# Program-order engine set of the hybrid step kernel, and the decay-segment arithmetic of its SSD prompt scan

A Trainium2 kernel in Tile, reviewed for correctness before it was run.

## The reference

~~~python
import math
import jax, jax.numpy as jnp
from jax import lax
import numpy as np
D_MODEL = 1024
BATCH = 1
SEQ = 1024
DEPTH = 1
DEC_BATCH = 8
DEC_SEQ = 4
PAST_LEN = 8192
PAGE_SIZE = 128
D_MIX = 2 * D_MODEL
POOL_WIDTH = D_MIX // 4
POOL_WINDOWS = (2, 4, 8, 16)
POOL_GROUPS = len(POOL_WINDOWS)
POOL_GDIM = POOL_WIDTH // POOL_GROUPS
POOL_BUF = max(POOL_WINDOWS) - 1
SSD_WIDTH = D_MIX // 2
SSD_HEAD_DIM = 64
SSD_HEADS = SSD_WIDTH // SSD_HEAD_DIM
SSD_GROUPS = 2
SSD_HPG = SSD_HEADS // SSD_GROUPS
SSD_STATE = 128
SSD_CHUNK = 128
SSD_GN = SSD_GROUPS * SSD_STATE
SSD_CONV_DIM = SSD_WIDTH + 2 * SSD_GN
CONV_WIDTH = 4
LRU_WIDTH = D_MIX // 4
LRU_HEADS = 8
LRU_HDIM = LRU_WIDTH // LRU_HEADS
LRU_C = 8.0
N_MEM = 256
MEM_HEADS = 4
MEM_HDIM = D_MODEL // MEM_HEADS
D_FF = -(-8 * D_MODEL // (3 * 256)) * 256
EPS = 1e-6
OFF_POOL = 0
OFF_Z = OFF_POOL + POOL_WIDTH
OFF_XBC = OFF_Z + SSD_WIDTH
OFF_DT = OFF_XBC + SSD_CONV_DIM
OFF_GATE = OFF_DT + SSD_HEADS
OFF_LRU = OFF_GATE + LRU_WIDTH
N_IN = OFF_LRU + LRU_WIDTH
kernel_name = "hybrid_pool_ssd_rglru_memxattn_step"
F32 = jnp.float32
def rmsnorm(x, g):
    xf = x.astype(F32)
    var = jnp.mean(xf * xf, axis=-1, keepdims=True)
    return (xf * lax.rsqrt(var + EPS) * g.astype(F32)).astype(x.dtype)
def causal_dwconv(x, buf, w, b):
    L = x.shape[1]
    xp = jnp.concatenate([buf.astype(x.dtype), x], axis=1)
    y = b
    for k in range(CONV_WIDTH):
        y = y + w[k] * xp[:, k:k + L]
    return y, xp[:, -(CONV_WIDTH - 1):]
def pool_mixer(u, buf, pos0, w_grp, scale):
    B, L, _ = u.shape
    up = jnp.concatenate([buf.astype(u.dtype), u], axis=1).astype(F32)
    cs = jnp.pad(jnp.cumsum(up, axis=1), ((0, 0), (1, 0), (0, 0)))
    end = cs[:, POOL_BUF + 1:]
    pos = pos0 + jnp.arange(L)
    outs = []
    for g, w in enumerate(POOL_WINDOWS):
        sl = slice(g * POOL_GDIM, (g + 1) * POOL_GDIM)
        start = cs[:, POOL_BUF + 1 - w:POOL_BUF + 1 - w + L, sl]
        cnt = jnp.minimum(pos + 1, w).astype(F32)[None, :, None]
        outs.append((end[..., sl] - start) / cnt)
    pooled = jnp.concatenate(outs, axis=-1) - up[:, POOL_BUF:]
    pooled = pooled.reshape(B, L, POOL_GROUPS, POOL_GDIM)
    y = jnp.einsum('blgc,gcd->blgd', pooled, w_grp.astype(F32)).reshape(B, L, POOL_WIDTH)
    y = y * scale.astype(F32)
    return y.astype(u.dtype), up[:, -POOL_BUF:].astype(u.dtype)
def ssd_mixer(z, xbc, dt_raw, conv_buf, h0, conv_w, conv_b, dt_bias, a_log, d_skip, norm_g):
    B, L, _ = z.shape
    G, K, P, N = SSD_GROUPS, SSD_HPG, SSD_HEAD_DIM, SSD_STATE
    xbc, new_conv = causal_dwconv(xbc, conv_buf, conv_w, conv_b)
    xbc = jax.nn.silu(xbc).astype(F32)
    xs = xbc[..., :SSD_WIDTH].reshape(B, L, G, K, P)
    Bm = xbc[..., SSD_WIDTH:SSD_WIDTH + SSD_GN].reshape(B, L, G, N)
    Cm = xbc[..., SSD_WIDTH + SSD_GN:].reshape(B, L, G, N)
    dt = jax.nn.softplus(dt_raw.astype(F32) + dt_bias.astype(F32)).reshape(B, L, G, K)
    A = -jnp.exp(a_log.astype(F32)).reshape(G, K)
    Q = min(SSD_CHUNK, L)
    nC = -(-L // Q)
    pad = nC * Q - L
    def chunk(t):
        t = jnp.pad(t, ((0, 0), (0, pad)) + ((0, 0),) * (t.ndim - 2))
        return t.reshape((B, nC, Q) + t.shape[2:])
    xs, Bm, Cm, dt = chunk(xs), chunk(Bm), chunk(Cm), chunk(dt)
    acs = jnp.cumsum(dt * A, axis=2)
    xdt = xs * dt[..., None]
    acs_t = jnp.einsum('bcqgk->bcgkq', acs)
    seg = acs_t[..., :, None] - acs_t[..., None, :]
    mask = jnp.tril(jnp.ones((Q, Q), dtype=bool))
    Lmat = jnp.where(mask, jnp.exp(jnp.where(mask, seg, 0.0)), 0.0)
    CB = jnp.einsum('bclgn,bcsgn->bcgls', Cm, Bm)
    y_diag = jnp.einsum('bcgls,bcgkls,bcsgkp->bclgkp', CB, Lmat, xdt)
    decay_st = jnp.exp(acs[:, :, -1:] - acs)
    states = jnp.einsum('bcsgn,bcsgk,bcsgkp->bcgkpn', Bm, decay_st, xdt)
    chunk_decay = jnp.exp(acs[:, :, -1])
    def step(h, inp):
        st, dec = inp
        return h * dec[..., None, None] + st, h
    h_init = h0.astype(F32).reshape(B, G, K, P, N)
    hT, starts = lax.scan(step, h_init, (jnp.moveaxis(states, 1, 0), jnp.moveaxis(chunk_decay, 1, 0)))
    starts = jnp.moveaxis(starts, 0, 1)
    y_off = jnp.einsum('bclgn,bcgkpn,bclgk->bclgkp', Cm, starts, jnp.exp(acs))
    y = y_diag + y_off + xs * d_skip.astype(F32).reshape(G, K)[..., None]
    y = y.reshape(B, nC * Q, SSD_WIDTH)[:, :L]
    y = rmsnorm(y * jax.nn.silu(z.astype(F32)), norm_g)
    return y.astype(z.dtype), new_conv, hT.reshape(B, SSD_HEADS, P, N).astype(z.dtype)
def rglru_mixer(gate_in, xr, conv_buf, h0, pos0, conv_w, conv_b, wa, ba, wx, bx, lam):
    B, L, _ = xr.shape
    xc, new_conv = causal_dwconv(xr, conv_buf, conv_w, conv_b)
    xf = xc.astype(F32)
    xh = xf.reshape(B, L, LRU_HEADS, LRU_HDIM)
    r = jax.nn.sigmoid(jnp.einsum('blhi,hij->blhj', xh, wa.astype(F32)) + ba.astype(F32)).reshape(B, L, LRU_WIDTH)
    i = jax.nn.sigmoid(jnp.einsum('blhi,hij->blhj', xh, wx.astype(F32)) + bx.astype(F32)).reshape(B, L, LRU_WIDTH)
    log_a = -LRU_C * r * jax.nn.softplus(-lam.astype(F32))
    a = jnp.exp(log_a)
    pos = pos0 + jnp.arange(L)
    mult = jnp.where((pos == 0)[None, :, None], 1.0, jnp.sqrt(-jnp.expm1(2.0 * log_a)))
    b_in = mult * i * xf
    b_in = b_in.at[:, 0].add(a[:, 0] * h0.astype(F32))
    def comb(lhs, rhs):
        a1, b1 = lhs
        a2, b2 = rhs
        return a1 * a2, a2 * b1 + b2
    _, h = lax.associative_scan(comb, (a, b_in), axis=1)
    y = h * jax.nn.gelu(gate_in.astype(F32))
    return y.astype(xr.dtype), new_conv, h[:, -1].astype(xr.dtype)
def mem_attention(u, k, v, wq, wo):
    B, L, _ = u.shape
    q = (u @ wq).reshape(B, L, MEM_HEADS, MEM_HDIM)
    s = jnp.einsum('blhd,bmhd->bhlm', q, k).astype(F32) * (MEM_HDIM ** -0.5)
    p = jax.nn.softmax(s, axis=-1).astype(v.dtype)
    o = jnp.einsum('bhlm,bmhd->blhd', p, v).reshape(B, L, D_MODEL)
    return o @ wo
def run_trunk(x, pos0, pool_s, sconv_s, ssd_s, lconv_s, lru_s, mem_k, mem_v, W):
    h = x
    n_pool, n_sconv, n_ssd, n_lconv, n_lru = [], [], [], [], []
    for l in range(DEPTH):
        u = rmsnorm(h, W['norm_mix'][l])
        proj = jnp.einsum('bld,de->ble', u, W['w_in'][l])
        ya, s1 = pool_mixer(proj[..., OFF_POOL:OFF_Z], pool_s[l], pos0, W['pool_w'][l], W['pool_scale'][l])
        yb, s2, s3 = ssd_mixer(proj[..., OFF_Z:OFF_XBC], proj[..., OFF_XBC:OFF_DT], proj[..., OFF_DT:OFF_GATE],
                               sconv_s[l], ssd_s[l], W['ssd_conv_w'][l], W['ssd_conv_b'][l], W['ssd_dt_bias'][l],
                               W['ssd_a_log'][l], W['ssd_d'][l], W['ssd_norm'][l])
        yc, s4, s5 = rglru_mixer(proj[..., OFF_GATE:OFF_LRU], proj[..., OFF_LRU:N_IN], lconv_s[l], lru_s[l], pos0,
                                 W['lru_conv_w'][l], W['lru_conv_b'][l], W['lru_wa'][l], W['lru_ba'][l],
                                 W['lru_wx'][l], W['lru_bx'][l], W['lru_lambda'][l])
        h = h + jnp.concatenate([ya, yb, yc], axis=-1) @ W['w_out'][l]
        h = h + mem_attention(rmsnorm(h, W['norm_mem'][l]), mem_k[l], mem_v[l], W['w_mem_q'][l], W['w_mem_o'][l])
        u = rmsnorm(h, W['norm_ffn'][l])
        h = h + (jax.nn.silu(u @ W['w_ffn_gate'][l]) * (u @ W['w_ffn_up'][l])) @ W['w_ffn_down'][l]
        n_pool.append(s1); n_sconv.append(s2); n_ssd.append(s3); n_lconv.append(s4); n_lru.append(s5)
    y = rmsnorm(h, W['norm_final'])
    return (y, jnp.stack(n_pool), jnp.stack(n_sconv), jnp.stack(n_ssd), jnp.stack(n_lconv), jnp.stack(n_lru))
def setup_inputs(seed: int = 0) -> dict:
    key = jax.random.key(seed)
    ks = iter(jax.random.split(key, 64))
    def nrm(shape, scale=1.0):
        return jax.random.normal(next(ks), shape, F32) * scale
    def gain(shape):
        return 1.0 + nrm(shape, 0.02)
    dt0 = jnp.exp(jax.random.uniform(next(ks), (DEPTH, SSD_HEADS), F32, math.log(1e-3), math.log(1e-1)))
    base = jax.random.uniform(next(ks), (DEPTH, LRU_WIDTH), F32, 0.9, 0.999) ** (1.0 / LRU_C)
    return {
        "x_prompt": nrm((BATCH, SEQ, D_MODEL)),
        "x_sample": nrm((DEC_BATCH, DEC_SEQ, D_MODEL)),
        "mem_prompt": nrm((BATCH, N_MEM, D_MODEL)),
        "state_pool": nrm((DEPTH, DEC_BATCH, POOL_BUF, POOL_WIDTH)),
        "state_ssd_conv": nrm((DEPTH, DEC_BATCH, CONV_WIDTH - 1, SSD_CONV_DIM)),
        "state_ssd": nrm((DEPTH, DEC_BATCH, SSD_HEADS, SSD_HEAD_DIM, SSD_STATE), 0.1),
        "state_lru_conv": nrm((DEPTH, DEC_BATCH, CONV_WIDTH - 1, LRU_WIDTH)),
        "state_lru": nrm((DEPTH, DEC_BATCH, LRU_WIDTH)),
        "cache_mem_k": nrm((DEPTH, DEC_BATCH, N_MEM, MEM_HEADS, MEM_HDIM)),
        "cache_mem_v": nrm((DEPTH, DEC_BATCH, N_MEM, MEM_HEADS, MEM_HDIM)),
        "norm_mix": gain((DEPTH, D_MODEL)),
        "w_in": nrm((DEPTH, D_MODEL, N_IN), D_MODEL ** -0.5),
        "pool_w": nrm((DEPTH, POOL_GROUPS, POOL_GDIM, POOL_GDIM), POOL_GDIM ** -0.5),
        "pool_scale": gain((DEPTH, POOL_WIDTH)),
        "ssd_conv_w": nrm((DEPTH, CONV_WIDTH, SSD_CONV_DIM), CONV_WIDTH ** -0.5),
        "ssd_conv_b": nrm((DEPTH, SSD_CONV_DIM), 0.01),
        "ssd_dt_bias": dt0 + jnp.log(-jnp.expm1(-dt0)),
        "ssd_a_log": jnp.log(jax.random.uniform(next(ks), (DEPTH, SSD_HEADS), F32, 1.0, 16.0)),
        "ssd_d": gain((DEPTH, SSD_HEADS)),
        "ssd_norm": gain((DEPTH, SSD_WIDTH)),
        "lru_conv_w": nrm((DEPTH, CONV_WIDTH, LRU_WIDTH), CONV_WIDTH ** -0.5),
        "lru_conv_b": nrm((DEPTH, LRU_WIDTH), 0.01),
        "lru_wa": nrm((DEPTH, LRU_HEADS, LRU_HDIM, LRU_HDIM), LRU_HDIM ** -0.5),
        "lru_ba": nrm((DEPTH, LRU_HEADS, LRU_HDIM), 0.01),
        "lru_wx": nrm((DEPTH, LRU_HEADS, LRU_HDIM, LRU_HDIM), LRU_HDIM ** -0.5),
        "lru_bx": nrm((DEPTH, LRU_HEADS, LRU_HDIM), 0.01),
        "lru_lambda": jnp.log(base / (1.0 - base)),
        "w_out": nrm((DEPTH, D_MIX, D_MODEL), D_MIX ** -0.5),
        "norm_mem": gain((DEPTH, D_MODEL)),
        "w_mem_q": nrm((DEPTH, D_MODEL, D_MODEL), D_MODEL ** -0.5),
        "w_mem_k": nrm((DEPTH, D_MODEL, D_MODEL), D_MODEL ** -0.5),
        "w_mem_v": nrm((DEPTH, D_MODEL, D_MODEL), D_MODEL ** -0.5),
        "w_mem_o": nrm((DEPTH, D_MODEL, D_MODEL), D_MODEL ** -0.5),
        "norm_ffn": gain((DEPTH, D_MODEL)),
        "w_ffn_gate": nrm((DEPTH, D_MODEL, D_FF), D_MODEL ** -0.5),
        "w_ffn_up": nrm((DEPTH, D_MODEL, D_FF), D_MODEL ** -0.5),
        "w_ffn_down": nrm((DEPTH, D_FF, D_MODEL), D_FF ** -0.5),
        "norm_final": gain((D_MODEL,)),
    }
def reference(x_prompt, x_sample, mem_prompt, state_pool, state_ssd_conv, state_ssd, state_lru_conv, state_lru,
              cache_mem_k, cache_mem_v, norm_mix, w_in, pool_w, pool_scale, ssd_conv_w, ssd_conv_b, ssd_dt_bias,
              ssd_a_log, ssd_d, ssd_norm, lru_conv_w, lru_conv_b, lru_wa, lru_ba, lru_wx, lru_bx, lru_lambda,
              w_out, norm_mem, w_mem_q, w_mem_k, w_mem_v, w_mem_o, norm_ffn, w_ffn_gate, w_ffn_up, w_ffn_down,
              norm_final):
    W = dict(norm_mix=norm_mix, w_in=w_in, pool_w=pool_w, pool_scale=pool_scale, ssd_conv_w=ssd_conv_w,
             ssd_conv_b=ssd_conv_b, ssd_dt_bias=ssd_dt_bias, ssd_a_log=ssd_a_log, ssd_d=ssd_d, ssd_norm=ssd_norm,
             lru_conv_w=lru_conv_w, lru_conv_b=lru_conv_b, lru_wa=lru_wa, lru_ba=lru_ba, lru_wx=lru_wx,
             lru_bx=lru_bx, lru_lambda=lru_lambda, w_out=w_out, norm_mem=norm_mem, w_mem_q=w_mem_q,
             w_mem_o=w_mem_o, norm_ffn=norm_ffn, w_ffn_gate=w_ffn_gate, w_ffn_up=w_ffn_up,
             w_ffn_down=w_ffn_down, norm_final=norm_final)
    dt = x_prompt.dtype
    p_mem_k = jnp.einsum('bmd,lde->lbme', mem_prompt, w_mem_k).reshape(DEPTH, BATCH, N_MEM, MEM_HEADS, MEM_HDIM)
    p_mem_v = jnp.einsum('bmd,lde->lbme', mem_prompt, w_mem_v).reshape(DEPTH, BATCH, N_MEM, MEM_HEADS, MEM_HDIM)
    z_pool = jnp.zeros((DEPTH, BATCH, POOL_BUF, POOL_WIDTH), dt)
    z_sconv = jnp.zeros((DEPTH, BATCH, CONV_WIDTH - 1, SSD_CONV_DIM), dt)
    z_ssd = jnp.zeros((DEPTH, BATCH, SSD_HEADS, SSD_HEAD_DIM, SSD_STATE), dt)
    z_lconv = jnp.zeros((DEPTH, BATCH, CONV_WIDTH - 1, LRU_WIDTH), dt)
    z_lru = jnp.zeros((DEPTH, BATCH, LRU_WIDTH), dt)
    y_prompt, p_pool, p_sconv, p_ssd, p_lconv, p_lru = run_trunk(
        x_prompt, 0, z_pool, z_sconv, z_ssd, z_lconv, z_lru, p_mem_k, p_mem_v, W)
    y_sample, s_pool, s_sconv, s_ssd, s_lconv, s_lru = run_trunk(
        x_sample, PAST_LEN, state_pool, state_ssd_conv, state_ssd, state_lru_conv, state_lru,
        cache_mem_k, cache_mem_v, W)
    return (y_prompt, y_sample, p_pool, p_sconv, p_ssd, p_lconv, p_lru, p_mem_k, p_mem_v,
            s_pool, s_sconv, s_ssd, s_lconv, s_lru)
_first_inputs = setup_inputs
def setup_inputs(seed=0):
    import zlib
    import numpy as np
    out = dict(_first_inputs(seed))
    spreads = {}
    factors = {'pool_scale': 8.0,
     'ssd_conv_b': 3.544,
     'ssd_d': 7.522,
     'ssd_norm': 4.805,
     'lru_ba': 8.0,
     'lru_bx': 8.0,
     'norm_mem': 8.0,
     'norm_ffn': 4.798,
     'norm_final': 2.726}
    for name, (base, spread) in spreads.items():
        noise = np.random.default_rng([zlib.crc32(name.encode()), seed]).standard_normal(out[name].shape)
        drawn = base * np.exp(spread * noise) if base else spread * noise
        out[name] = __import__('jax').numpy.asarray(drawn.astype(out[name].dtype))
    for name, factor in factors.items():
        out[name] = (out[name] * factor).astype(out[name].dtype)
    return out
_narrow_inputs = setup_inputs
def setup_inputs(seed=0):
    out = dict(_narrow_inputs(seed))
    wider = {'pool_scale': 3.07, 'ssd_d': 3.74, 'norm_mem': 4.81, 'norm_final': 3.06}
    for name, times in wider.items():
        mean = out[name].mean()
        out[name] = (mean + times * (out[name] - mean)).astype(out[name].dtype)
    return out
_drawn_inputs = setup_inputs
def setup_inputs(seed=0):
    import zlib
    import numpy as np
    out = dict(_drawn_inputs(seed))
    spreads = {}
    factors = {}
    for name, (base, spread) in spreads.items():
        noise = np.random.default_rng([zlib.crc32(name.encode()), seed]).standard_normal(out[name].shape)
        drawn = base * np.exp(spread * noise) if base else spread * noise
        out[name] = __import__('jax').numpy.asarray(drawn.astype(out[name].dtype))
    for name, factor in factors.items():
        out[name] = (out[name] * factor).astype(out[name].dtype)
    return out
~~~

## The kernel before

This version deadlocked:

~~~text
DeadlockException: Deadlock detected!
Tile diag_8057 (needed by I-8058, InstMemset from kernel.py::835) is waiting for a slot of tag 'rbc' of pool 'rp' (bufs=1); all of that tag's slots are held by rbc_ssd_6319.
Tile nv1991_11662 (needed by I-11665, InstMemset from kernel.py::158) is waiting for a slot of tag 'nv' of pool 'sp' (bufs=2); all of that tag's slots are held by nv1978_11567, nv1982_11607.
Tile yh1152_6905 (needed by I-6907, InstActivation from kernel.py::737) is waiting for a slot of tag 'slot' of pool 'sl' (bufs=28); all of that tag's slots are held by yh1070_6334, yh1097_6483, yh1108_6568, yh1121_6657, yh1132_6742, yh1145_6831, yl1071_6335, yl1098_6484, yl1109_6569, yl1122_6658, yl1133_6743, yl1146_6832, zh1051_6274, zh1053_6276, zh1055_6278, zh1057_6280, zh1059_6282, zh918_5315, zh942_5469, zh969_5625, zl1052_6275, zl1054_6277, zl1056_6279, zl1058_6281, zl1060_6283, zl919_5316, zl943_5470, zl970_5626.
Tile wraw1171_7019 (needed by I-7020, InstDMACopy from kernel.py::91) is waiting for a slot of tag 'wraw' of pool 'wp' (bufs=3); all of that tag's slots are held by wraw1157_6914, wraw1158_6918, wraw1170_7015.
Tile whi1168_7013 (needed by I-7017, InstActivation from kernel.py::92) is waiting for a slot of tag 'whi' of pool 'wp' (bufs=2); all of that tag's slots are held by whi1139_6805, whi1155_6912.
[cut]
~~~

Parts that the change does not touch are left out, as marked.

~~~python
import heapq
import itertools
from contextlib import ExitStack
import concourse.bass as bass
import concourse.tile as tile
from concourse import mybir
from concourse._compat import with_exitstack
F32 = mybir.dt.float32
F32R = mybir.dt.float32r
AF = mybir.ActivationFunctionType
OP = mybir.AluOpType
PSUM = bass.MemoryType.PSUM
P = 128
SEQ, NB, NS = 1024, 8, 4
ST = NB * NS
T = SEQ + ST
CW = 352
NCH = 3
LASTP = SEQ - 2 * CW
DM = 1024
KD = DM // P
FF = 2816
FT = FF // P
FGROUPS = ((0, 6), (6, 6), (12, 6), (18, 4))
LAST = ((0, 400), (400, 800), (800, T))
POOL_WINDOWS = (2, 4, 8, 16)
EPS = 1e-6
NCK = SEQ // P
CY = 15 + CW
def _offsets():
    widths = dict(conv=16 * 5, pscale=4, gmix=8, gmem=8, gffn=8, gfin=8, gssd=8, dskip=8, alog=16, dtb=16,
                  lba=4, lbx=4, lam=4, lh0=32, sconv=288, lconv=96, icnt=64)
    out, at = {}, 0
    for k, w in widths.items():
        out[k] = (at, at + w)
        at += w
    return out, at
COFF, NCONST = _offsets()
MOFF = dict(tri=(0, 128), ident=(128, 256), tris=(256, 352), blk=(352, 448), bsel=(448, 456))
NMASK = 456
SOFF, _at = {}, 0
for _k, _w in dict(ppool=60, psconv=36, plconv=12, plru=4, spool=480, ssconv=288, slconv=96, slru=32).items():
    SOFF[_k] = (_at, _at + _w)
    _at += _w
NSMALL = _at
@with_exitstack
def hybrid_step(ctx, tc, xT, memT, consts_d, masks_d, wbd_d, poolw_d, spool_d, w_kv, w_xbc, w_dt, w_lg, w_pool, w_z, h0_d,
                w_out1, w_out2, w_q, kc_d, vc_d, w_o, w_gu, w_down,
                yT, ktT, vN, smallo, pssd, sssd):
    nc = tc.nc
    ctx.enter_context(tc.manual_schedule(engines={mybir.EngineType.PE, mybir.EngineType.SP, mybir.EngineType.DVE}))
    cp = ctx.enter_context(tc.tile_pool(name="cp", bufs=1))
    wp = ctx.enter_context(tc.tile_pool(name="wp", bufs=2))
    sl = ctx.enter_context(tc.tile_pool(name="sl", bufs=28))
    ps = ctx.enter_context(tc.tile_pool(name="ps", bufs=4, space=PSUM))
    dr = ctx.enter_context(tc.tile_pool(name="dr", bufs=1, space=bass.MemoryType.DRAM))
    cnt = [0]
    def nm(s):
        cnt[0] += 1
        return f"{s}{cnt[0]}"
    def slot(dt=F32, name="s"):
        return sl.tile([P, T], dt, tag="slot", name=nm(name))
    now, queue = [0], []
    def spawn(gen):
        step(gen)
    def step(gen):
        n = next(gen, None)
        if n is not None:
            heapq.heappush(queue, (now[0] + n, next(order), gen))
    def tick():
        now[0] += 1
        while queue and queue[0][0] <= now[0]:
            step(heapq.heappop(queue)[2])
    def drain():
        while queue:
            tick()
    order = itertools.count()
    def mmps():
        return ps.tile([P, CW], F32, tag="mm", name=nm("mm"), bufs=3)
    def smps(shape=(P, 512), name="sm"):
        return ps.tile(list(shape), F32, tag="sm", name=nm(name), bufs=5)
    def load_split(src, n):
        hi = wp.tile([P, n], F32R, tag="whi", name=nm("whi"), bufs=2, padded_shape=[P, 1024])
        lo = wp.tile([P, n], F32R, tag="wlo", name=nm("wlo"), bufs=2, padded_shape=[P, 1024])
        split_into(src, n, hi, lo)
        return hi, lo
    def split_into(src, n, hi, lo):
        for a in range(0, n, 512):
            b = min(a + 512, n)
            raw = wp.tile([P, b - a], F32, tag="wraw", name=nm("wraw"), bufs=3, padded_shape=[P, 512])
            nc.sync.dma_start(raw, src[:, a:b])
            nc.scalar.activation(hi[:, a:b], raw, AF.Copy)
            nc.vector.tensor_tensor(lo[:, a:b], raw, hi[:, a:b].bitcast(F32), op=OP.subtract)
    def strips():
        lists = [(w_xbc[m], DM) for m in (8, 10, 0, 1, 2, 3, 9, 11, 4, 5, 6, 7)]
        lists += [(w_pool[g], DM) for g in range(4)]
        lists += [(w_lg[4 * j + t], DM) for t in range(4) for j in range(2)]
        lists += [(w_z[m], DM) for m in range(8)]
        lists += [(w_out2[m], DM) for m in range(8)] + [(w_out1[m], DM) for m in range(8)]
        lists += [(w_q[m], DM) for m in range(8)]
        lists += [(w_o[g, m], 512) for g in range(2) for m in range(8)]
        for f0, nf in FGROUPS:
            lists += [(w_gu[j, f], DM) for f in range(f0, f0 + nf) for j in range(2)]
            if f0 + nf < FT:
                lists += [(w_down[m, :, f0 * P:(f0 + nf) * P], nf * P) for m in range(8)]
        ahead = None
        for s, n in lists:
            w, ahead = ahead, load_split(s, n)
            if w is not None:
                yield w
        yield ahead
    weights = strips()
    def unit(out, w, xs, cols, kk):
        whi, wlo = w
        for k in range(kk):
# ... lines 116 to 125 left out
    cst = cp.tile([P, NCONST], F32, name="cst")
    msk = cp.tile([P, NMASK], F32, name="msk")
    ones = cp.tile([P, P], F32, name="ones")
# ... lines 129 to 138 left out
    sp = ctx.enter_context(tc.tile_pool(name="sp", bufs=2))
# ... lines 140 to 147 left out
    def rstd(c, acc, rbc, n0=0, n1=2):
# ... lines 149 to 154 left out
        v = sp.tile([P, 3], F32, tag="nv", name=nm("nv"))
        r = sp.tile([P, 3], F32, tag="nr", name=nm("nr"))
        q = sp.tile([P, 3], F32, tag="nq", name=nm("nq"))
# ... lines 158 to 163 left out
        for t in range(3):
            nc.tensor.transpose(pb[:, t * P:t * P + w[t]], r[:w[t], t:t + 1].to_broadcast([w[t], P]), ident[:w[t], :w[t]])
        nc.scalar.activation(rbc[:, ch(c)], pb[:, :CW], AF.Copy)
        ready[c] = True
# ... lines 168 to 177 left out
    def upair(hi, lo, src, gname, m, cols):
        nc.scalar.activation(hi[:, cols], src, AF.Copy, scale=cc(gname, m))
        nc.vector.scalar_tensor_tensor(lo[:, cols], src, cc(gname, m), hi[:, cols].bitcast(F32), op0=OP.mult, op1=OP.subtract)
    ya_dram = dr.tile([P, 8, T], F32, name="ya_dram")
    acs_dram = dr.tile([P, P], F32, name="acs_dram")
    h_dram = dr.tile([P, 8, T], F32, name="h_dram")
    mx_ = ExitStack()
    tp = mx_.enter_context(tc.tile_pool(name="tp", bufs=2))
    sd = mx_.enter_context(tc.tile_pool(name="sd", bufs=1))
    outs = sd.tile([P, NSMALL], F32, name="outs")
# ... lines 188 to 190 left out
    kv_order = ExitStack()
    kv_order.enter_context(tc.manual_schedule(engines={mybir.EngineType.Activation, mybir.EngineType.DVE}))
    mhi = [slot(F32R, "mhi")[:, :DM].rearrange("p (k m) -> p k m", k=4) for _ in range(2)]
    mlo = [slot(F32R, "mlo")[:, :DM].rearrange("p (k m) -> p k m", k=4) for _ in range(2)]
# ... lines 195 to 200 left out
    def split(i, pieces=1):
        hi, lo = slot(F32R, "kvh")[:, :DM], slot(F32R, "kvl")[:, :DM]
        for a in range(0, DM, DM // pieces):
            b = slice(a, a + DM // pieces)
            nc.scalar.activation(hi[:, b], raws[i % 6][:, b], AF.Copy)
            nc.vector.tensor_tensor(lo[:, b], raws[i % 6][:, b], hi[:, b].bitcast(F32), op=OP.subtract)
        kvw[i] = hi, lo
    mem3 = memT.rearrange("(k p) m -> p k m", p=P)
    def load_mem(j, a, b):
        nc.sync.dma_start(mr[j][:, a:b], mem3[:, 4 * j + a:4 * j + b, :])
    def split_mem(j, a, b):
        for k in range(a, b, 2):
            nc.scalar.activation(mhi[j][:, k:k + 2], mr[j][:, k:k + 2], AF.Copy)
            nc.vector.tensor_tensor(mlo[j][:, k:k + 2], mr[j][:, k:k + 2], mhi[j][:, k:k + 2].bitcast(F32), op=OP.subtract)
    load_mem(0, 0, 2)
    issue(0, 2)
# ... lines 217 to 244 left out
    for m in range(8):
        beside(m)
        pk = ps.tile([P, 256], F32, tag="mm", name=nm("pk"), bufs=3)
        unit(pk, kvw[m], mpairs, slice(0, 256), KD)
        kt = tp.tile([P, 256], F32, tag="cy", name=nm("kt"), bufs=5, padded_shape=[P, CY])
        nc.scalar.activation(kt, pk, AF.Copy)
        nc.scalar.dma_start(ktT[m * P:(m + 1) * P, :], kt)
    wdt = tp.tile([P, KD * 16], F32, tag="cy", name="wdt", bufs=5, padded_shape=[P, CY])
# ... lines 253 to 256 left out
    pv = [ps.tile([P, 512], F32, tag="mm", name=nm("pvv"), bufs=3) for _ in range(3)] + [smps(name="pvv")]
# ... lines 258 to 272 left out
    nc.scalar.activation(dpad3[:, :, :16], wdt3, AF.Copy)
    nc.vector.tensor_tensor(dpad3[:, :, 32:48], wdt3, dpad3[:, :, :16].bitcast(F32), op=OP.subtract)
    drain()
    kv_order.close()
    for i in range(2):
        for j in range(2):
            vn = sd.tile([P, 512], F32, tag="seg", name=nm("vn"), bufs=4)
# ... lines 280 to 285 left out
    for c in range(NCH):
        for k in range(KD):
            x, (hi, lo) = xs[k][:, ch(c)], u[k]
            nc.vector.scalar_tensor_tensor(x, x, cc("gmix", k), rb0[:, ch(c)], op0=OP.mult, op1=OP.mult)
            nc.scalar.activation(hi[:, ch(c)], x, AF.Copy)
            (nc.gpsimd if k % 2 else nc.vector).tensor_tensor(lo[:, ch(c)], x, hi[:, ch(c)].bitcast(F32), op=OP.subtract)
    def softplus(p, x, n):
        tt = lambda tag: tp.tile([P, n], F32, tag=tag, name=nm("sp"), bufs=1, padded_shape=[P, CY])
        e, t, s = tt("lr"), tt("li"), tt("lh")
        nc.vector.tensor_scalar(e, x, -1.0, None, op0=OP.mult)
        nc.vector.tensor_tensor(e, e, x, op=OP.min)
        nc.scalar.activation(e, e, AF.Exp)
        nc.vector.tensor_scalar(t, e, 2.0, None, op0=OP.add)
# ... lines 299 to 308 left out
    dA = sd.tile([P, 144], F32, name="dA")
    acs = sd.tile([P, 144], F32, name="acs")
    dst = sd.tile([P, 144], F32, name="dst")
    eacs = sd.tile([P, 144], F32, name="eacs")
    cd = sd.tile([P, 256], F32, name="cd")
    dt = sd.tile([P, 144], F32, name="dt")
    m4 = sd.tile([P, 4], F32, name="m4")
    hb = sd.tile([P, 8], F32, name="hb")
# ... lines 317 to 324 left out
    def time_steps():
        dts = tp.tile([48, 96], F32, tag="cy", name="dts", bufs=5, padded_shape=[P, CY])
        nc.vector.tensor_copy(dts.rearrange("p (r t) -> p r t", r=3), dtT[:48, None, SEQ:].to_broadcast([48, 3, ST]))
        yield 3
        pt = smps(name="pdt")
# ... lines 330 to 332 left out
        dtx = tp.tile([P, 144], F32, tag="cy", name="dtx", bufs=5, padded_shape=[P, CY])
        nc.gpsimd.memset(dtx, 0.0)
        dth = lambda n, a, t0, t1: pt[:n, t0 * 48:t1 * 48].rearrange("p (t h) -> p t h", h=48)[:, :, a:a + 16]
        for n, t0, t1 in ((P, 0, 8), (96, 8, 9)):
            d3 = dtx[:n, t0 * 16:t1 * 16].rearrange("p (t h) -> p t h", h=16)
            nc.vector.tensor_tensor(d3, dth(n, 0, t0, t1), cc("dtb")[:n, None, :].to_broadcast([n, t1 - t0, 16]), op=OP.add)
            nc.vector.tensor_tensor(d3, d3, dth(n, 32, t0, t1), op=OP.add)
        softplus(dt, dtx, 144)
        aneg = sd.tile([P, 16], F32, name="aneg")
        nc.scalar.activation(aneg, cc("alog"), AF.Exp)
        nc.vector.tensor_scalar(aneg, aneg, -1.0, None, op0=OP.mult)
        nc.vector.tensor_tensor(dA.rearrange("p (t h) -> p t h", h=16), dt.rearrange("p (t h) -> p t h", h=16),
                                aneg[:, None, :].to_broadcast([P, 9, 16]), op=OP.mult)
        dAb = tp.tile([ST, NB, 16], F32, tag="cy", name="dAb", bufs=5, padded_shape=[P, 23, 16])
        nc.vector.tensor_tensor(dAb, dA[:ST, None, 128:].to_broadcast([ST, NB, 16]),
                                mk("bsel")[:ST][:, :, None].to_broadcast([ST, NB, 16]), op=OP.mult)
        nc.vector.tensor_scalar(m4, cc("lam"), -1.0, None, op0=OP.mult)
        spl = sd.tile([P, 4], F32, name="spl")
# ... lines 351 to 360 left out
        nc.tensor.matmul(pa[:, 288:416], ones[:ST], dAb.rearrange("p b h -> p (b h)"), start=True, stop=True)
        nc.gpsimd.memset(acs, 0.0)
        nc.vector.tensor_copy(acs[:, :128], pa[:, :128])
        nc.vector.tensor_copy(acs[:96, 128:], pa[:96, 128:144])
        nc.gpsimd.memset(dst, 0.0)
        nc.vector.tensor_tensor(dst[:, :128], pa[:, 144:272], acs[:, :128], op=OP.subtract)
        nc.vector.tensor_tensor(dst[:96, 128:], pa[:96, 272:288], acs[:96, 128:], op=OP.subtract)
        nc.scalar.activation(dst, dst, AF.Exp)
        nc.scalar.activation(eacs, acs, AF.Exp)
        nc.scalar.activation(cd[:, :128], pa[:, 144:272], AF.Exp)
        nc.scalar.activation(cd[:, 128:], pa[:, 288:416], AF.Exp)
        yield 4
        pat = smps((P, P), name="pat")
        nc.tensor.transpose(pat, acs[:, :128], ident)
        at = tp.tile([P, P], F32, tag="cy", name="acsT", bufs=5, padded_shape=[P, CY])
        nc.vector.tensor_copy(at, pat)
        nc.sync.dma_start(acs_dram, at)
    c0 = COFF["conv"][0]
    nc.vector.tensor_scalar(cst[:, c0:c0 + 60], cst[:, c0:c0 + 60], 0.5, None, op0=OP.mult)
    smp = lambda t: t.rearrange("p (b j) -> p b j", b=NB)
    def conv_unit(c, psum, conv_i, sstate, pout, sout, prev, y):
        raw = tp.tile([P, 3 + CW], F32, tag="raw", name=nm("raw"), bufs=3)
        if c == 0:
            nc.gpsimd.memset(raw[:, :3], 0.0)
        else:
            nc.gpsimd.tensor_copy(raw[:, :3], prev[:, CW:CW + 3])
        w = [cc("conv", conv_i * 5 + j) for j in range(5)]
        n = CW if c < 2 else LASTP
        nc.scalar.activation(raw[:, 3:], psum, AF.Copy)
        nc.scalar.activation(y, psum, AF.Identity, scale=w[3], bias=w[4])
        for j in (2, 1, 0):
            nc.vector.scalar_tensor_tensor(y[:, :n], raw[:, j:j + n], w[j], y[:, :n], op0=OP.mult, op1=OP.add)
        if c == 2:
            rs = tp.tile([P, NB, 7], F32, tag="rs", name=nm("rs"), bufs=2)
            nc.gpsimd.tensor_copy(rs[:, :, 0:3], smp(sstate))
            nc.gpsimd.tensor_copy(rs[:, :, 3:7], smp(raw[:, 3 + n:]))
            for j in (2, 1, 0):
                nc.vector.scalar_tensor_tensor(smp(y[:, n:]), rs[:, :, j:j + 4], w[j], smp(y[:, n:]), op0=OP.mult, op1=OP.add)
            nc.gpsimd.tensor_copy(pout, raw[:, n:n + 3])
            nc.gpsimd.tensor_copy(smp(sout), rs[:, :, 4:7])
        return raw
    xbc = [None] * 12
    def xbc_proj(tiles):
        for m in tiles:
            w = next(weights)
            xbc[m] = slot(name=f"xbc{m}_")
            raw = None
            for c in range(NCH):
                if m == 8:
                    dt_unit(c)
                p = mmps()
                unit(p, w, u, ch(c), KD)
                y = tp.tile([P, CW], F32, tag="cy", name=nm("cy"), bufs=5, padded_shape=[P, CY])
                raw = conv_unit(c, p, m, cc("sconv", m * 24, 24), so("psconv")[:, m * 3:m * 3 + 3],
                                so("ssconv")[:, m * 24:m * 24 + 24], raw, y)
                o = xbc[m][:, ch(c)]
                nc.scalar.activation(o, y, AF.Tanh)
                nc.vector.scalar_tensor_tensor(o, o, 1.0, y, op0=OP.add, op1=OP.mult)
    r8 = lambda t: t.rearrange("p (h q) -> p h q", h=8)
    def ssd_prompt(g):
        Bt, Ct = xbc[8 + g], xbc[10 + g]
        hs = sd.tile([P, 512], F32, tag=f"h{g}", name=nm("h"), bufs=1)
        tk = lambda c: slice(c * P, (c + 1) * P)
        h0 = lambda c: c * 16 + g * 8
        bc8 = lambda t, c: t[:, h0(c):h0(c) + 8][:, :, None].to_broadcast([P, 8, 64])
        def load(c):
            segs = [sd.tile([P, 4, P], F32, tag="seg", name=nm("seg"), bufs=4) for _ in range(2)]
            for q in range(2):
                nc.sync.dma_start(segs[q], acs_dram[None, h0(c) + 4 * q:h0(c) + 4 * q + 4, :].to_broadcast([P, 4, P]))
            return segs
        def first(c, segs):
            ea = sd.tile([P, 4, P], F32, tag="ea", name=nm("ea"), bufs=1)
            for q in range(2):
                seg, h = segs[q], h0(c) + 4 * q
                for i in range(2 if c else 0):
                    half = slice(i * 64, i * 64 + 64)
                    nc.scalar.activation(ea[half, 2 * q:2 * q + 2], seg[half].rearrange("p (j i) l -> p i j l", i=2)[:, i], AF.Exp)
                nc.vector.tensor_tensor(seg, seg, acs[:, h:h + 4][:, :, None].to_broadcast([P, 4, P]), op=OP.subtract)
                nc.vector.tensor_scalar(seg, seg, 0.0, None, op0=OP.min)
                nc.scalar.activation(seg, seg, AF.Exp)
            pcb = smps(name="pcb")
            nc.tensor.matmul(pcb[:, :P], Bt[:, tk(c)], Ct[:, tk(c)], start=True, stop=True)
            nc.tensor.transpose(pcb[:, P:2 * P], Bt[:, tk(c)], ident)
            cbm = sd.tile([P, P], F32, tag="cbm", name=nm("cbm"), bufs=1)
            nc.vector.tensor_tensor(cbm, pcb[:, :P], tri, op=OP.mult)
            btok = sd.tile([P, P], F32, tag="btok", name=nm("btok"), bufs=1)
            nc.scalar.activation(btok, pcb[:, P:2 * P], AF.Copy)
            px = smps(name="px")
            for j in range(4):
                nc.tensor.transpose(px[:, j * P:(j + 1) * P], xbc[4 * g + j][:, tk(c)], ident)
            xdt = sd.tile([P, 512], F32, tag="xdt", name=nm("xdt"), bufs=2)
            nc.vector.tensor_tensor(r8(xdt), r8(px), bc8(dt, c), op=OP.mult)
            xdd = sd.tile([P, 512], F32, tag="xdd", name=nm("xdd"), bufs=1)
            (nc.vector if g else nc.gpsimd).tensor_tensor(r8(xdd), r8(xdt), bc8(dst, c), op=OP.mult)
            for seg in segs:
                nc.gpsimd.tensor_tensor(seg, seg, cbm[:, None, :].to_broadcast([P, 4, P]), op=OP.mult)
            return segs, ea, xdt, xdd, btok
        def second(c, segs, ea, xdt, xdd, btok):
            yt = sd.tile([P, 4, P], F32, tag="yt", name=nm("yt"), bufs=1)
            j4 = lambda t: t.rearrange("p (j l) -> p j l", j=4)
            if c:
                po = smps(name="po")
                for j in range(4):
                    nc.tensor.matmul(po[:, j * P:(j + 1) * P], hs[:, j * P:(j + 1) * P], Ct[:, tk(c)], start=True, stop=True)
                nc.vector.tensor_tensor(yt, j4(po), ea, op=OP.mult)
                nc.gpsimd.tensor_tensor(r8(hs), r8(hs), bc8(cd, c), op=OP.mult)
            pst = smps(name="pst")
            nc.tensor.matmul(pst, btok, xdd, start=True, stop=True)
            if c:
                nc.vector.tensor_tensor(hs, hs, pst, op=OP.add)
            else:
                nc.vector.tensor_copy(hs, pst)
            pdg = smps(name="pdg")
            for h in range(8):
                a, b = h % 2 * 64, h // 2 * P
                nc.tensor.matmul(pdg[a:a + 64, b:b + P], xdt[:, h * 64:(h + 1) * 64], segs[h // 4][:, h % 4, :], start=True, stop=True)
            for j in range(4):
                m = 4 * g + j
                x, y = xbc[m][:, tk(c)], pdg[:, j * P:(j + 1) * P]
                nc.vector.scalar_tensor_tensor(x, x, cc("dskip", m), y, op0=OP.mult, op1=OP.add)
                if c:
                    nc.gpsimd.tensor_tensor(x, x, yt[:, j, :], op=OP.add)
        segs = load(0)
        for c in range(NCK):
            a = first(c, segs)
            yield 4
            if c < NCK - 1:
                segs = load(c + 1)
            second(c, *a)
            yield 2
        nc.scalar.dma_start(pssd[:, g * 512:(g + 1) * 512], hs)
    def ssd_sample(g):
        tk = slice(SEQ, T)
        hsl = slice(128 + g * 8, 136 + g * 8)
        Bt, Ct = xbc[8 + g], xbc[10 + g]
        cs = sd.tile([P, ST], F32, tag="cs", name=nm("cs"), bufs=1)
        nc.scalar.activation(cs, Ct[:, tk], AF.Copy)
        rep3 = lambda t: t[:, None, tk].to_broadcast([P, 3, ST])
        ex = sd.tile([ST, 8, 64], F32, tag="hx", name=nm("ex"), bufs=1, padded_shape=[P, 8, 64])
        nc.vector.tensor_copy(ex, eacs[:ST, hsl][:, :, None].to_broadcast([ST, 8, 64]))
        r3 = [tp.tile([P, 96], F32, tag="r3", name=nm("r3"), bufs=5) for _ in range(5)]
        nc.scalar.activation(r3[4].rearrange("p (r t) -> p r t", r=3), rep3(Bt), AF.Copy)
        for j in range(4):
# ... lines 504 to 509 left out
        ebc = sd.tile([P, 4, ST], F32, tag="ebc", name=nm("ebc"), bufs=1)
# ... lines 511 to 514 left out
        cbm = sd.tile([ST, ST], F32, tag="cbms", name=nm("cbms"), bufs=1)
        nc.vector.tensor_tensor(cbm, pcb[:ST, :ST], tris[:, :ST], op=OP.mult)
        b3 = sd.tile([96, P], F32R, tag="b3", name=nm("b3"), bufs=1)
        nc.scalar.activation(b3, pcb[:96, P:2 * P], AF.Copy)
        nc.vector.tensor_tensor(b3[64:96], pcb[64:96, P:2 * P], b3[64:96].bitcast(F32), op=OP.subtract)
        px = smps(name="pxs")
        for j in range(4):
            nc.tensor.transpose(px[:96, j * P:(j + 1) * P], r3[j], ident)
        bcs = lambda t: t[:96, hsl][:, :, None].to_broadcast([96, 8, 64])
        xdt = sd.tile([96, 512], F32, tag=f"h{g}", name=nm("xdts"), bufs=1, padded_shape=[P, 512])
        nc.vector.tensor_tensor(r8(xdt), r8(px[:96]), bcs(dt), op=OP.mult)
        xdd = sd.tile([96, 512], F32, tag="hx", name=nm("xdds"), bufs=1, padded_shape=[P, 512])
        nc.vector.tensor_tensor(r8(xdd), r8(xdt), bcs(dst), op=OP.mult)
        x3 = sd.tile([96, 512], F32R, tag="x3", name=nm("x3"), bufs=1)
        nc.scalar.activation(x3, xdd, AF.Copy)
        nc.vector.tensor_tensor(x3[32:64], xdd[32:64], x3[32:64].bitcast(F32), op=OP.subtract)
        yield 2
        pq = smps(name="pqs")
        for j in range(8):
            nc.tensor.matmul(pq[:ST, j * ST:(j + 1) * ST], dA[:ST, hsl.start + j:hsl.start + j + 1].to_broadcast([ST, ST]),
                             tris[:, :ST], start=True, stop=True)
        seg = sd.tile([ST, 8, ST], F32, tag="segs", name=nm("segs"), bufs=1)
        nc.vector.tensor_tensor(seg, pq[:ST, :256].rearrange("p (h l) -> p h l", h=8),
                                acs[:ST, hsl][:, :, None].to_broadcast([ST, 8, ST]), op=OP.subtract)
        nc.vector.tensor_scalar(seg, seg, 0.0, None, op0=OP.min)
        nc.scalar.activation(seg, seg, AF.Exp)
        nc.vector.tensor_tensor(seg, seg, cbm[:, None, :].to_broadcast([ST, 8, ST]), op=OP.mult)
        yield 5
        ysm = sd.tile([P, 4, ST], F32, tag="ysm", name=nm("ysm"), bufs=1)
        pdia = smps(name="pdia")
        for j in range(8):
            nc.tensor.matmul(pdia[j % 2 * 64:j % 2 * 64 + 64, j // 2 * ST:(j // 2 + 1) * ST], xdt[:ST, j * 64:(j + 1) * 64],
                             seg[:, j, :], start=True, stop=True)
        nc.vector.tensor_copy(ysm, pdia[:, :128].rearrange("p (j l) -> p j l", j=4))
        yof = sd.tile([P, 4, ST], F32, tag="yof", name=nm("yof"), bufs=1)
        for b in range(NB):
            h0 = sd.tile([P, 512], F32, tag="hx" if b % 2 else f"h{g}", name=nm("h0"), bufs=1)
            nc.sync.dma_start(h0, h0_d[b, :, g * 512:(g + 1) * 512])
            bm = sd.tile([96, P], F32R, tag="bm", name=nm("bm"), bufs=1)
# ... lines 554 to 559 left out
            nc.vector.tensor_copy(yof[:, :, b * NS:(b + 1) * NS], pof[:, :16].rearrange("p (j l) -> p j l", j=4))
            nc.gpsimd.tensor_tensor(r8(h0), r8(h0), cd[:, 128 + b * 16 + g * 8:136 + b * 16 + g * 8][:, :, None].to_broadcast([P, 8, 64]),
                                    op=OP.mult)
            pst = smps(name="psts")
# ... lines 564 to 576 left out
    def lru_unit(t, c, p, raw, wbd, a, s, xgs):
        xc = tp.tile([P, CW], F32, tag="cy", name=nm("xc"), bufs=5, padded_shape=[P, CY])
# ... lines 579 to 585 left out
        lt = lambda n: tp.tile([P, CW], F32, tag="l" + n, name=nm("l" + n), bufs=1, padded_shape=[P, CY])
# ... lines 587 to 594 left out
        xg = tp.tile([P, CW], F32, tag="px", name=nm("xg"), bufs=3, padded_shape=[P, CY])
# ... lines 596 to 606 left out
        tv = tp.tile([P, NB], F32, tag="tv", name=nm("tv"), bufs=2)
# ... lines 608 to 613 left out
    def gate_unit(t, c, p, s):
        gt = tp.tile([P, CW], F32, tag="cy", name=nm("gt"), bufs=5, padded_shape=[P, CY])
# ... lines 616 to 619 left out
    def lru():
        for t in range(4):
            wbd = sd.tile([P, 2, P], F32, tag="wbd", name=nm("wbd"), bufs=2)
# ... lines 623 to 635 left out
    H = 15
    def pool_unit(g, win, c, p, raws, pw):
        n = CW if c < 2 else LASTP
        raw = tp.tile([P, H + CW], F32, tag="px", name=nm("praw"), bufs=3)
# ... lines 640 to 645 left out
        if c == 2:
            rs = tp.tile([P, NB, H + NS], F32, tag="prs", name=nm("prs"), bufs=1)
# ... lines 648 to 651 left out
        pl = tp.tile([P, CW], F32, tag="cy", name=nm("pl"), bufs=5, padded_shape=[P, CY])
        s, L, d, i, lo = raw, H + n, 1, 0, 0
        while d < win:
            o = tp.tile([P, H + CW], F32, tag=("li", "lh")[i], name=nm("pws"), bufs=1)
            lo += d
            (nc.vector if d == 1 or d == 4 else nc.gpsimd).tensor_tensor(o[:, lo:L], s[:, lo:L], s[:, lo - d:L - d], op=OP.add)
            s, i, d = o, 1 - i, 2 * d
        nc.vector.scalar_tensor_tensor(pl[:, :n], s[:, H:H + n], 1.0 / win, raw[:, H:H + n], op0=OP.mult, op1=OP.subtract)
        if c == 0:
            e = tp.tile([P, 16], F32, tag="pe", name=nm("pe"), bufs=1)
            nc.vector.tensor_tensor(e, s[:, H:H + 16], cc("icnt", g * 16, 16), op=OP.mult)
            nc.vector.tensor_tensor(pl[:, :16], e, raw[:, H:H + 16], op=OP.subtract)
        if c == 2:
            s, d, i, lo = rs, 1, 0, 0
            while d < win:
                o = tp.tile([P, NB, H + NS], F32, tag=f"psb{i}", name=nm("psb"), bufs=1)
                lo += d
                nc.gpsimd.tensor_tensor(o[:, :, lo:], s[:, :, lo:], s[:, :, lo - d:H + NS - d], op=OP.add)
                s, i, d = o, 1 - i, 2 * d
            nc.vector.scalar_tensor_tensor(smp(pl[:, n:]), s[:, :, H:], 1.0 / win, rs[:, :, H:], op0=OP.mult, op1=OP.subtract)
        yield 5
        pp = smps((P, CW), name="pp")
        nc.tensor.matmul(pp, pw, pl, start=True, stop=True)
        ya = tp.tile([P, CW], F32, tag="lr", name=nm("ya"), bufs=1, padded_shape=[P, CY])
        nc.scalar.activation(ya, pp, AF.Copy, scale=cc("pscale", g))
        nc.scalar.dma_start(ya_dram[:, g, ch(c)], ya)
    def pool():
        for g, win in enumerate(POOL_WINDOWS):
            pw = sd.tile([P, P], F32, tag="wbd", name=nm("pw"), bufs=2, padded_shape=[P, 2 * P])
# ... lines 681 to 689 left out
    def z_proj(ms):
        for m in ms:
            if m == 0:
                z_acc.extend(sd.tile([P, CW], F32, tag="seg", name=nm("zacc"), bufs=4, padded_shape=[P, 512]) for _ in range(NCH))
# ... lines 694 to 696 left out
            for c in range(NCH):
                p = mmps()
                unit(p, w, u, ch(c), KD)
                zt = tp.tile([P, CW], F32, tag="cy", name=nm("zt"), bufs=5, padded_shape=[P, CY])
# ... lines 701 to 703 left out
                sq = tp.tile([P, CW], F32, tag="cy", name=nm("sq"), bufs=5, padded_shape=[P, CY]) if m else None
# ... lines 705 to 722 left out
    rp = ctx.enter_context(tc.tile_pool(name="rp", bufs=1))
    rbc = rp.tile([P, T], F32, tag="rbc", name="rbc_ssd")
    bp_ = ExitStack()
    bp = bp_.enter_context(tc.tile_pool(name="bp", bufs=1))
    h = [bp.tile([P, T], F32, tag="h", name=nm("h"), bufs=8) for _ in range(8)]
# ... lines 728 to 731 left out
    def reload():
        for i in range(8):
            t = bp.tile([P, T], F32, tag="yr", name=nm("yr"), bufs=2)
            nc.sync.dma_start(t, ya_dram[:, i, :])
            hi, lo = slot(F32R, "yh"), slot(F32R, "yl")
            nc.scalar.activation(hi, t, AF.Copy)
            nc.vector.tensor_tensor(lo, t, hi.bitcast(F32), op=OP.subtract)
            ypairs.append((hi, lo))
            yield 5
    spawn(reload())
    for m in range(8):
# ... lines 743 to 745 left out
        for c in range(NCH):
            p = mmps()
            unit(p, w, z_pairs, ch(c), 8)
            def evac(m=m, c=c, p=p):
                t = bp.tile([P, CW], F32, tag="ev", name=nm("ev"), bufs=3)
# ... lines 751 to 762 left out
    acc = rp.tile([P, T], F32, tag="acc", name="acc_mem", bufs=1)
    for m in range(8):
        w = next(weights)
        for c in range(NCH):
            p = mmps()
            unit(p, w, ypairs, ch(c), 8)
            tmp = bp.tile([P, CW], F32, tag="ev", name=nm("ev"), bufs=3)
# ... lines 770 to 772 left out
    s2 = ctx.enter_context(tc.tile_pool(name="s2", bufs=1))
    slot2 = lambda dt, name: s2.tile([P, T], dt, tag="slot2", name=nm(name), bufs=5)
    with ExitStack() as at:
        ap = at.enter_context(tc.tile_pool(name="ap", bufs=1))
        o = [None] * 8
        qq = [None] * 8
        rt = ap.tile([P, 9], F32, name="rt")
        nrt = ap.tile([P, 9], F32, name="nrt")
        def token_rstd():
            yield 4
            pv = smps(name="pv")
            for t in range(9):
                n = min(P, T - t * P)
                nc.tensor.matmul(pv[:n, t:t + 1], acc[:, t * P:t * P + n], ones[:, :1], start=True, stop=True)
            v = ap.tile([P, 9], F32, name="tv")
            q = ap.tile([P, 9], F32, name="tq")
# ... lines 789 to 794 left out
        def softmax(src, rows, out, t):
            mx = sp.tile([P, 1], F32, tag="mx", name=nm("mx"), bufs=4)
            sm = sp.tile([P, 1], F32, tag="smx", name=nm("smx"), bufs=4)
            nc.vector.tensor_reduce(mx[:rows], src, axis=mybir.AxisListType.X, op=OP.max)
            nc.vector.tensor_tensor(mx[:rows], mx[:rows], nrt[:rows, t:t + 1], op=OP.mult)
            nc.scalar.activation(out, src, AF.Exp, scale=rt[:rows, t:t + 1], bias=mx[:rows], accum_out=sm[:rows])
            nc.vector.reciprocal(sm[:rows], sm[:rows])
            nc.vector.tensor_scalar(out, out, sm[:rows], None, op0=OP.mult)
        def halves(hi, lo, src, eng=nc.vector):
            nc.scalar.activation(hi, src, AF.Copy)
            eng.tensor_tensor(lo, src, hi.bitcast(F32), op=OP.subtract)
        def q_proj(ms):
            for m in ms:
# ... lines 808 to 813 left out
        def raw_tile(src):
            t = ap.tile([P, 2, 256], F32, tag="kvraw", name=nm("kvraw"), bufs=3)
            nc.sync.dma_start(t, src)
            return t
        def cache_pairs():
            ahead = []
            for hd in range(4):
                for src in (kc_d, vc_d):
                    for b in range(NB):
                        hi = ap.tile([P, 2, 256], F32R, tag="kvhi", name=nm("kvhi"), bufs=3)
                        lo = ap.tile([P, 2, 256], F32R, tag="kvlo", name=nm("kvlo"), bufs=3)
# ... lines 825 to 833 left out
        diag = rp.tile([P, T], F32R, tag="rbc", name="diag")
        nc.gpsimd.memset(diag.bitcast(F32), 0.0)
        twice = ap.tile([2 * ST, ST], F32, name="twice")
# ... lines 837 to 839 left out
        def cached(name, side):
# ... lines 841 to 853 left out
            out = ap.tile([2 * ST, 256], F32, tag="cout", name=nm("cout"), bufs=1)
            nc.scalar.activation(out, pr, AF.Copy)
            return out
        def sample_head(hd):
# ... lines 858 to 864 left out
            pr = ap.tile([P, 256], F32, tag="prob", name=nm("probs"), bufs=4)
# ... lines 866 to 881 left out
        def head(hd):
# ... lines 883 to 889 left out
            for lt in range(13):
                if lt < 8:
# ... lines 892 to 896 left out
                    prs[lt] = ap.tile([P, 256], F32, tag="prob", name=nm("prob"), bufs=4)
                    softmax(pss, P, prs[lt], lt)
                if 2 <= lt < 10:
                    i = lt - 2
                    if i % 2 == 0:
                        pts[i // 2] = ap.tile([P, 2, 2, 256], F32R, tag="pt", name=nm("pt"), bufs=2)
# ... lines 903 to 920 left out
        def opairs(g):
            r = []
            for m in range(4 * g, 4 * g + 4):
                hi, lo = slot(F32R, "oh"), slot(F32R, "ol")
                for c in range(NCH):
                    nc.scalar.activation(hi[:, ch(c)], o[m][:, ch(c)], AF.Copy)
                    nc.vector.tensor_tensor(lo[:, ch(c)], o[m][:, ch(c)], hi[:, ch(c)].bitcast(F32), op=OP.subtract)
                r.append((hi, lo))
            return r
# ... lines 930 to 941 left out
        def w_o_half(g, op):
            for m in range(8):
# ... lines 944 to 946 left out
                for c in range(NCH):
                    p = mmps()
                    unit(p, w, op, ch(c), 4)
                    if g:
                        tmp = ap.tile([P, CW], F32, tag="ev", name=nm("ev"), bufs=2)
# ... lines 952 to 959 left out
        rbc = rp.tile([P, T], F32, tag="rbc", name="rbc_ffn")
        u = [(slot(F32R, "uh"), slot2(F32R, "ul") if m < 4 else slot(F32R, "ul")) for m in range(8)]
        w_o_half(1, op1)
    with tc.tile_pool(name="fp", bufs=1) as fp:
        def hidden(f0, nf):
            hid = []
            for f in range(f0, f0 + nf):
# ... lines 967 to 969 left out
                hl = slot(F32R, "hl") if f - f0 < 3 else fp.tile([P, T], F32R, tag="hl", name=nm("hl"), bufs=3)
                for c in range(NCH):
# ... lines 972 to 974 left out
                    def evac(c=c, pg=pg, pu=pu, hh=hh, hl=hl):
                        t1 = fp.tile([P, CW], F32, tag="t1", name=nm("t1"), bufs=2)
                        t2 = fp.tile([P, CW], F32, tag="t2", name=nm("t2"), bufs=2)
# ... lines 978 to 981 left out
                        nc.scalar.activation(hh[:, ch(c)], t2, AF.Copy)
                        nc.vector.tensor_tensor(hl[:, ch(c)], t2, hh[:, ch(c)].bitcast(F32), op=OP.subtract)
                    spawn(scaled(c, evac))
                hid.append((hh, hl))
# ... lines 986 to 1005 left out
        def finish(a, b, sq, n0, n1):
# ... lines 1007 to 1009 left out
            v, r, q = (fp.tile([P, 4], F32, tag=t, name=nm(t), bufs=2) for t in ("fv", "fr", "fq"))
            nc.gpsimd.memset(v, 1.0)
            cuts = [(t, t * P, min(n, t * P + P)) for t in range(-(-n // P))]
            for t, i, j in cuts:
                nc.tensor.matmul(pv[:j - i, t:t + 1], acc[:, a + i:a + j], ones[:, :1], start=True, stop=False)
# ... lines 1015 to 1022 left out
            for t, i, j in cuts:
                nc.tensor.transpose(pb[:, i:j], r[:j - i, t:t + 1].to_broadcast([j - i, P]), ident[:j - i, :j - i])
            nc.scalar.activation(rbc[:, a:b], pb[:, :n], AF.Copy)
            for m in (0, 3, 1, 2, 6, 4, 5, 7):
# ... lines 1027 to 1029 left out
        for a, b in LAST:
            for m in range(8):
                p = ps.tile([P, b - a], F32, tag="mm", name=nm("mm"), bufs=3)
# ... lines 1033 to 1035 left out
                sq = fp.tile([P, b - a], F32, tag="sq", name=nm("sq"), bufs=3, padded_shape=[P, 400])
# ... lines 1037 to 1045 left out
_OUTS = dict(yT=(DM, T), ktT=(DM, 256), vN=(256, DM), smallo=(P, NSMALL), pssd=(P, DM), sssd=(NB, P, DM))
def _layout(i):
# ... lines 1048 to 1078 left out
    m[:ST, 256:352] = np.tile((ss <= ls) & (ss // NS == ls // NS), 3)
    m[:ST, 352:448] = np.tile(ss // NS == ls // NS, 3)
# ... lines 1081 to 1124 left out
def kernel(**inputs):
# ... lines 1126 to 1130 left out
    args = {k: nc.dram_tensor(k, a.shape, mybir.dt.from_np(a.dtype), kind="ExternalInput").ap() for k, a in arrays.items()}
    args |= {k: nc.dram_tensor(k, s, F32, kind="ExternalOutput").ap() for k, s in _OUTS.items()}
# ... lines 1133 to 1137 left out
~~~

## The change

The kernel keeps PE and SP in the order in which the code issues them and lets Tile's scheduler place Vector work by priority. The key/value section keeps its own ordered window for Activation and Vector. In the SSD prompt scan, the decay exponent `min(seg - acs, 0)` becomes one two-op `tensor_scalar` per head with a per-partition scalar. This replaces a broadcast subtract and a separate clamp over four heads.

~~~diff
--- before.py
+++ after.py
@@ -47,9 +47,9 @@
 def hybrid_step(ctx, tc, xT, memT, consts_d, masks_d, wbd_d, poolw_d, spool_d, w_kv, w_xbc, w_dt, w_lg, w_pool, w_z, h0_d,
                 w_out1, w_out2, w_q, kc_d, vc_d, w_o, w_gu, w_down,
                 yT, ktT, vN, smallo, pssd, sssd):
     nc = tc.nc
-    ctx.enter_context(tc.manual_schedule(engines={mybir.EngineType.PE, mybir.EngineType.SP, mybir.EngineType.DVE}))
+    ctx.enter_context(tc.manual_schedule(engines={mybir.EngineType.PE, mybir.EngineType.SP}))
     cp = ctx.enter_context(tc.tile_pool(name="cp", bufs=1))
     wp = ctx.enter_context(tc.tile_pool(name="wp", bufs=2))
     sl = ctx.enter_context(tc.tile_pool(name="sl", bufs=28))
     ps = ctx.enter_context(tc.tile_pool(name="ps", bufs=4, space=PSUM))
@@ -434,10 +434,10 @@
                 seg, h = segs[q], h0(c) + 4 * q
                 for i in range(2 if c else 0):
                     half = slice(i * 64, i * 64 + 64)
                     nc.scalar.activation(ea[half, 2 * q:2 * q + 2], seg[half].rearrange("p (j i) l -> p i j l", i=2)[:, i], AF.Exp)
-                nc.vector.tensor_tensor(seg, seg, acs[:, h:h + 4][:, :, None].to_broadcast([P, 4, P]), op=OP.subtract)
-                nc.vector.tensor_scalar(seg, seg, 0.0, None, op0=OP.min)
+                for j in range(4):
+                    nc.vector.tensor_scalar(seg[:, j], seg[:, j], acs[:, h + j:h + j + 1], 0.0, op0=OP.subtract, op1=OP.min)
                 nc.scalar.activation(seg, seg, AF.Exp)
             pcb = smps(name="pcb")
             nc.tensor.matmul(pcb[:, :P], Bt[:, tk(c)], Ct[:, tk(c)], start=True, stop=True)
             nc.tensor.transpose(pcb[:, P:2 * P], Bt[:, tk(c)], ident)
~~~

## The check

The check is the build for the chip, then a run in the instruction-level simulator with its race detector on. The run must end, and the outputs must be finite and agree with the reference within bounds. The ways it can end:

A. it passes
B. a data race: two accesses to the same memory (SBUF, PSUM or DRAM) that nothing orders, a PSUM bank conflict among them
C. a semaphore race: a wait that different increments can meet, or an increment or clear that is not ordered with a wait and can change what the wait sees
D. deadlock or hang: instructions wait on each other for ever, whether the build finds the cycle, the simulator stops, or the run times out
E. NaN or inf turns up in an output or on the way
F. wrong values: finite, but they differ from the reference by more than the check allows
G. a read of memory that was never written or still holds another tile's data, or an access out of bounds
H. the build refuses the kernel: no space, an operand or instruction that the hardware rules do not allow, or a check of the builder such as low-precision accumulation
I. the chip stops the program with an error

## The review, before the run

**Slot deadlock in the `w_out2` phase (largest risk).** The old message shows all 28 `slot` buffers held: eight `zh`/`zl` pairs (16) and six `yh`/`yl` pairs (12). The seventh `reload` pair, `yh1152`, must wait for z slots. Those are freed only after every `unit(p, w, z_pairs, ch(c), 8)` has run.

With DVE in program order, the seventh pair's `nc.vector.tensor_tensor(lo, t, hi.bitcast(F32), ...)` stood ahead of later Vector work. That work includes the `lo` halves of the weights. The message supports this: `whi1155` has its slot while `wraw1157` and `wraw1158` are still held, so the Vector subtraction that would release them never ran. Behind that stop PE gets neither weights nor free PSUM, and the z slots never come free.

With DVE out of the outer set, the weight splits and evacuations may pass the blocked subtraction. PE finishes the z units, and the seventh and eighth pairs then get slots.

**Does SP still close a cycle?** `reload` issues eight `yr` loads over `bufs=2`. Six are consumed by the six pairs that fit, and the seventh and eighth occupy the two buffers. The eighth load needs only the sixth to be released, which is possible. No ninth load exists, so the weight DMAs behind it on SP are not blocked. ACT and GpSimd are not ordered here. PE does not need `ypairs` until `w_out1`, after the z units.

**Nested ordering.** `kv_order` still orders Activation and DVE, then closes before the prompt stages. The old build reported its deadlock in later stages, with nothing visible from the key/value section. That window is unchanged.

**`diag`, `rbc_ffn` and `nv` waits.** These wait for a predecessor in a `bufs=1` or `bufs=2` tag. They look like consequences of the stalled phase. `diag` needs `rbc_ssd` released by the evacuations, which can now run.

**Fused segment arithmetic.** `seg[:, j]` is [128, 128] and `acs[:, h + j:h + j + 1]` is [128, 1]. The old broadcast `acs[:, h:h + 4][:, :, None]` paired head `j` with the same column. The operation is data minus scalar, then `min` with 0.0, so fp32 values should not change. The largest column is 112 + 8 + 4 + 3 = 127, inside the 144 columns of `acs` and inside the written prompt part. The Trainium skill's page on DVE scalar operands allows a per-partition fp32 scalar, and an instruction immediate is fp32. The build should accept the mix.

**Ordering on `seg`.** The `ea` activations read `seg` before the in-place Vector writes. Then `nc.scalar.activation(seg, seg, AF.Exp)` reads all four slices. Tile derives the write-after-read and read-after-write waits from overlap. The four slices are disjoint and together cover the 512 columns, so no byte is left unclamped.

**NaN or inf.** The clamp to at most 0 still precedes `Exp`, so the masked upper triangle cannot overflow. At c = 0, `ea` is not written, because its loop is `range(2 if c else 0)`, and not read, because `yt` is used only under `if c`.

**PSUM.** `mm` has 3 buffers and `sm` has 5, so 8 banks. The change adds no tile. The new operands are all in SBUF.

**Space.** No pool or shape changes, and the old version traced through to scheduling before it stopped.

**Vector reordering.** The code shown has no Vector state outside tile accesses, so free ordering is covered by tracked dependencies. First writes within a tag still follow code order.

**Least trusted place.** The slot chain across `reload`, the weight split and the `w_out2` evacuations. Lines 751 to 762 are not shown, and the deadlock list is cut, so a second cycle through another tag cannot be excluded completely.

Chances: A 0.79, B 0.02, C 0.01, D 0.09, E 0.01, F 0.04, G 0.01, H 0.03, I 0.00.

Forecast: A

## The result

The version passed the check.

## Why

**The old deadlock, in code order.** First come the `z` pairs, which hold 16 of the 28 `slot` buffers. Then come six `yh`/`yl` pairs of `reload`, which hold the other 12. After them stands I-6907, the `nc.scalar.activation(hi, t, AF.Copy)` that first writes `yh1152`. Directly behind it stands that pair's `nc.vector.tensor_tensor(lo, t, hi.bitcast(F32), op=OP.subtract)`. Later still come `whi1155_6912`, `wraw1157_6914` and `wraw1158_6918`. By the counter in `nm`, these belong to one `load_split` call, with 1156 as its `wlo`.

`yh1152` waits for a slot, which only the release of the `z` pairs can give while the `ypairs` are still to be read. The `z` pairs are released when the units `unit(p, w, z_pairs, ch(c), 8)` have all run. Those units need weight strips whose `lo` half a Vector subtraction writes, and evacuations. With DVE in program order, every later Vector instruction stood behind the subtraction that waits for `yh1152`. The message fits: `whi1155` has its slot, but both its raw tiles are still held.

**What opens the cycle.** The outer set is now `engines={mybir.EngineType.PE, mybir.EngineType.SP}`. A Vector subtraction that is not ready no longer holds back the weight splits behind it. First writes within the tag `slot` keep code order, but `wlo` and `ev` are other tags.

**SP, still in order.** `yr` has `bufs=2` and `reload` makes eight loads. The held list contains `yh1145` and `yl1146`, the sixth pair, so that pair is not short of slots. Loads seven and eight can sit in the two buffers, and no ninth load blocks the weight DMAs.

**The key/value section.** `kv_order` still names Activation and DVE and closes before the prompt stages. Its order is untouched.

**Free Vector order.** The `seg` slices, `ea`, and the `Exp` in place are all tile accesses, so Tile derives the waits. The passing run had the race detector on.

**The new arithmetic.** `seg[:, j]` takes `acs[:, h + j:h + j + 1]`, the same column that the broadcast `acs[:, h:h + 4]` gave head `j`. The order is subtract, then `min` with 0.0, in fp32. The highest column is 112 + 8 + 4 + 3 = 127, within the written prompt columns. Four slices cover the whole tile before `Exp`.

**Slips that would have broken it (not run).**
- `h0(c) + j` in place of `h + j` would give the second segment the first one's heads: finite, wrong values.
- `min` before `subtract` would leave positive exponents in the masked entries (l < s). An overflow there, multiplied by the zeros of `cbm`, would give NaN.
- A Vector entry kept in the outer set would leave the old order in force.

**What is not settled.** Both edits went in together; neither was run alone. The arithmetic creates no tile, so it is an unlikely cure. The deadlock list is cut, and the `diag` and `nv` waits are explained as consequences only by inference. The strip of `whi1155` is not counted out to a trip, and the evacuation bodies are left out. No timing is shown.

## On a chip

The pass does not show the accuracy margin on a chip: the Trainium skill's page "ScalarE: Activation LUTs" measures `Exp` off by up to 165 ULP on trn2 for inputs in [1, 2), and nothing shown says how closely the simulator follows those tables. Run time on a chip, and any gain from the fused instruction or the freer Vector order, rests on nothing shown.

## The review in hindsight

The forecast was right. The deciding step was reading the 28 holders as 16 `z` and 12 `y` buffers, and then naming the blocked Vector subtraction of the seventh pair as what stood ahead of the weights' `lo` halves. From that it followed that taking DVE out of the ordered set removes the link.

The second useful step was to test the engine that stays ordered: "No ninth load exists, so the weight DMAs behind it on SP are not blocked." Six pairs that have slots and two `yr` buffers account for all eight loads.

The arithmetic was checked against the old form by column index and by the order of the two operations. The review also said that the cut list and the missing evacuation lines keep a second cycle from being excluded completely, which matches what the evidence allows. No real flaw stands out.

## What to carry to other kernels

When a slot deadlock is reported, count the holders by kind, then look in code order for an instruction of a program-ordered engine that waits for the scarce slot and stands ahead of the work that would free it. Taking that engine out of the ordered set can open the cycle, but check the engines that stay ordered with the same count of loads against buffers. When a broadcast operation is split into per-column instructions with a scalar operand, check the column index, the order of the two operations and that the slices cover the whole tile.
